# A change to a kernel

A Trainium2 kernel in raw Bass. Each change is traced through the code before it is run; then its result is given, and at the end why.

## The inputs

From the reference program:

~~~python
D_MODEL = 1024
BATCH = 1
SEQ = 1024
DEPTH = 1
DEC_BATCH = 8
DEC_SEQ = 8
PAST_LEN = 2048
PAGE_SIZE = 128
D_SSM = D_MODEL // 2
SSM_GROUP = 16
N_SSM_GROUPS = D_SSM // SSM_GROUP
SSM_STATE = 64
D_ATT = D_MODEL - D_SSM
HEAD_DIM = 64
N_HEADS = D_ATT // HEAD_DIM
N_KV_HEADS = 4
Q_PER_KV = N_HEADS // N_KV_HEADS
N_IDX_HEADS = 4
IDX_DIM = 64
TOPK_KEYS = 256
Q_BLOCK = 128
N_EXPERTS = 64
TOP_K_EXPERTS = 6
D_EXPERT = 256
ROUTED_SCALE = 2.5
MOE_BLOCK = 128
ALPHA = (2 * DEPTH) ** 0.25
BETA = (8 * DEPTH) ** -0.25
LN_EPS = 1e-5
DT_MIN = 1e-3
DT_MAX = 1e-1
IN_SIZES = (D_SSM, N_HEADS * HEAD_DIM, N_KV_HEADS * HEAD_DIM, N_KV_HEADS * HEAD_DIM,
            N_IDX_HEADS * IDX_DIM, IDX_DIM, N_IDX_HEADS)
kernel_name = 'hymba_s5_dsa_moe_decode_step'
~~~

The reference program's inputs, by name, type and shape:

~~~text
x_prompt: float32 [1, 1024, 1024]
x_sample: float32 [8, 8, 1024]
c_prompt: float32 [1, 1024]
c_sample: float32 [8, 1024]
cache_k: float32 [1, 160, 128, 4, 64]
cache_v: float32 [1, 160, 128, 4, 64]
cache_kidx: float32 [1, 160, 128, 64]
state_ssm_re: float32 [1, 8, 32, 64]
state_ssm_im: float32 [1, 8, 32, 64]
page_table: int32 [8, 16]
w_ada: float32 [1, 1024, 6144]
b_ada: float32 [1, 6144]
w_in: float32 [1, 1024, 1860]
ssm_a_re: float32 [1, 32, 64]
ssm_a_im: float32 [1, 32, 64]
ssm_log_dt: float32 [1, 32]
ssm_b_re: float32 [1, 32, 64, 16]
ssm_b_im: float32 [1, 32, 64, 16]
ssm_c_re: float32 [1, 32, 16, 64]
ssm_c_im: float32 [1, 32, 16, 64]
ssm_d: float32 [1, 512]
w_glu: float32 [1, 512, 512]
b_glu: float32 [1, 512]
g_ssm_out: float32 [1, 512]
g_att_out: float32 [1, 512]
w_out: float32 [1, 1024, 1024]
ln1_g: float32 [1, 1024]
ln1_b: float32 [1, 1024]
w_router: float32 [1, 1024, 64]
b_router: float32 [1, 64]
w_e1: float32 [1, 64, 1024, 256]
w_e3: float32 [1, 64, 1024, 256]
w_e2: float32 [1, 64, 256, 1024]
w_s1: float32 [1, 1024, 256]
w_s3: float32 [1, 1024, 256]
w_s2: float32 [1, 256, 1024]
ln2_g: float32 [1, 1024]
ln2_b: float32 [1, 1024]
~~~

## The kernel

This version passes the check below. Parts that the changes do not touch are left out, as marked.

~~~python
from contextlib import ExitStack
import numpy as np
import concourse.bass as bass
from concourse import mybir
from concourse.alu_op_type import AluOpType as ALU
ACT = mybir.ActivationFunctionType
F32 = mybir.dt.float32
BF16 = mybir.dt.bfloat16
I32 = mybir.dt.int32
U16 = mybir.dt.uint16
AX = mybir.AxisListType.X
P = 128
D = 1024
KD = D // P
# ... lines 15 to 40 left out
LANES, QUEUES = P // SUB, 6
TRIOS = QUEUES // LANES
TURNS = -(-(TOK * TOPE // SUB + EXPERTS) // QUEUES)
STEPS = TURNS * TRIOS
SLOTS = STEPS * P
FETCHES = EXPERTS + QUEUES
SPLIT = P // QUEUES * QUEUES
ROWS = (TILES + 1) * P
TRASH = ROWS
ACC = TRASH + P
NEG = -1e30
HELD = []
def new_sem(nc, name):
    HELD.append(nc.alloc_semaphore(name))
    return HELD[-1]
# ... lines 56 to 61 left out
        self.sem, self.n = sem, 0
# ... lines 63 to 66 left out
def make_constants(nc, cst):
    with ExitStack() as ctx:
        made = new_sem(nc, "constants_made")
        block = ctx.enter_context(nc.Block())
        @block.gpsimd
        def _(pool):
            nc.gpsimd.memset(cst["ident"][:], 0.0).then_inc(made, 1)
# ... lines 74 to 76 left out
            nc.gpsimd.affine_select(out=cst["ident"][:], in_=cst["ident"][:], pattern=[[-1, P]],
# ... lines 78 to 83 left out
def ada_phase(nc, cst, psum, a, scr, modT, cf, hT, w_next, w_land, mod_out):
    NR = 1 + NB
    LANES, LBANKS, RING, XR, XB = 4, 3, 2, 2, 3
    XG = 2 * TILES + 1
    with ExitStack() as ctx:
        def sb(name, shape, dt=F32):
            return ctx.enter_context(nc.sbuf_tensor(name, shape, dt))
        def sem(name):
            return new_sem(nc, name)
# ... lines 93 to 95 left out
        wa = sb("wa", [P, RING, 6 * D])
# ... lines 97 to 100 left out
        w_in = [sem(f"wa_in{i}") for i in range(RING)]
# ... lines 102 to 108 left out
        def _(sp):
            def load_wa(k):
                sp.dma_start(wa[:, k % RING], a["w_ada"][0].rearrange("(p k) n -> p k n", k=KD)[:, k]
                             ).then_inc(w_in[k % RING], 16)
# ... lines 113 to 133 left out
            for k in range(RING, KD):
                sp.wait_ge(mod_ps, k - RING + 1)
# ... lines 136 to 198 left out
        def _(pe):
            ident = cst["ident"]
            def mod_rows(k):
                pe.wait_ge(w_in[k % RING], 16 * (k // RING + 1))
                for b in range(LBANKS):
                    for l in range(LANES):
                        n = LANES * b + l
                        mm = pe.matmul(psum[32 * l:32 * l + 32, 1 + b, :], cT[:, k],
                                       wa[:, k % RING, n * 512:(n + 1) * 512], start=(k == 0), stop=(k == KD - 1))
                mm.then_inc(mod_ps, 1)
            def turn_x(t):
                pe.wait_ge(x_land[t % XR], 16 * (t // XR + 1))
                for c in range(2 if t < TILES else 1):
# ... lines 212 to 215 left out
                    if t < TILES:
                        for j in range(4):
                            mm = pe.transpose(bank[:, j * P:(j + 1) * P], xt[:, t % XR, 4 * c + j:D:KD], ident[:])
                    else:
                        for k in range(KD):
                            mm = pe.transpose(bank[:, k * NS:(k + 1) * NS], xt[0:NS, t % XR, k:D:KD],
                                              ident[0:NS, 0:NS])
                    mm.then_inc(x_ps, 1)
            pe.wait_ge(silu_done, 2)
            for k in range(KD):
                mm = pe.transpose(psum[:, 0, k * NR:(k + 1) * NR], c_sig[:, k:D:KD], ident[0:NR, 0:NR])
            mm.then_inc(cT_ps, 1)
            pe.wait_ge(cT_sb, 2)
            for k in range(RING):
# ... lines 230 to 232 left out
            for k in range(RING, KD):
# ... lines 234 to 237 left out
            for q in range(NQ):
                mm = pe.transpose(psum[:, 7, q * PAIRS:(q + 1) * PAIRS], z["rows"][:, q], ident[0:PAIRS, 0:PAIRS])
# ... lines 240 to 242 left out
            for l, bank in enumerate((4, 5, 6, 0)):
                rows = slice(32 * l, 32 * l + NR)
                for k in range(KD):
                    mm = pe.matmul(psum[64 * (l % 2):64 * (l % 2) + 64, bank, k * NR:(k + 1) * NR],
                                   mod[rows, 0, k:512:KD], ident[rows, 32 * l:32 * l + NR], start=True, stop=True)
            mm.then_inc(mT_ps, 1)
def project_phase(nc, cst, psum, a, o, modT, act_t, hT, w, w_land, mod_out):
    H_DVE = 5
    with ExitStack() as ctx:
        def sb(name, shape, dt=F32):
            return ctx.enter_context(nc.sbuf_tensor(name, shape, dt))
        def sem(name):
            return new_sem(nc, name)
# ... lines 256 to 332 left out
        def _(pe):
            for g, (kind, i, c) in enumerate(groups):
# ... lines 335 to 359 left out
                if kind == "krow":
# ... lines 361 to 363 left out
                    for b in range(2):
                        mm = pe.transpose(bank[0:n, b * P:(b + 1) * P], act_t["kT"][:, b, first:first + n],
                                          cst["ident"][:])
                    mm.then_inc(ps_full, 1)
                    continue
                if kind == "ki":
                    if i == 0:
                        wait_read(pe, max(j for j, x in enumerate(groups) if x[0] == "vk"))
                    for t in range(i, min(i + 4, TILES + 1)):
                        n = tokens(t)[1]
                        for half in range(2):
                            mm = pe.matmul(bank[IDX * half:IDX * half + IDX, (t - i) * P:(t - i) * P + n],
                                           vk[0:n, t, C_KI - C_V:C_WI - C_V], cst["ident"][0:n, 0:n],
# ... lines 377 to 395 left out
def ssm_row_buffers(nc, ctx):
    def sb(name, shape, dt=F32):
        return ctx.enter_context(nc.sbuf_tensor(name, shape, dt))
# ... lines 399 to 402 left out
    z |= {n: new_sem(nc, "rows_" + n) for n in ("landed", "sin_in", "sin_out", "made", "ps", "read")}
    return z
def ssm_rows(nc, dve, chain, z):
# ... lines 406 to 418 left out
    def exp(out, x, n):
        magic, ln_hi = 12582912.0, 0.693145751953125
        ln_lo = float(np.log(2.0) - ln_hi)
        r, kk, acc, ki = e1[:, 0:n], e2[:, 0:n], e3[:, 0:n], ei[:, 0:n]
# ... lines 423 to 426 left out
        ts(acc, r, 1 / 40320.0, 1 / 5040.0, ALU.mult, ALU.add)
        for c in (720.0, 120.0, 24.0, 6.0, 2.0, 1.0, 1.0):
            tt(acc, acc, r, ALU.mult)
            ts(acc, acc, 1 / c, None, ALU.add)
        ts(ki, kk, 127.0, 8388608.0, ALU.add, ALU.mult)
        tt(out, acc, ki.bitcast(F32), ALU.mult)
# ... lines 433 to 490 left out
def ssm_tables_phase(nc, cst, psum, a, o, t, s):
    M = PAIRS
    with ExitStack() as ctx:
        def sb(name, shape, dt=F32):
            return ctx.enter_context(nc.sbuf_tensor(name, shape, dt))
        def sem(name):
            return new_sem(nc, name)
# ... lines 498 to 648 left out
        def _(pe):
            ident = cst["ident"]
            pe.wait_ge(c_land, 32)
            for i in range(2):
                for q in range(4):
                    for g in range(2):
                        sel = ident[:].rearrange("p (m g i) -> p m g i", g=2, i=GCH)[:, :, g]
# ... lines 656 to 665 left out
            for i in range(2):
                for q in range(4):
                    if i:
                        pe.wait_ge(wt_read, q + 1)
                    for m in range(4):
                        mm = pe.transpose(psum[:, 4 + q, m * P:(m + 1) * P],
                                          wz[:, i, 4 * q + m].rearrange("p s j -> p (s j)"), ident[:])
# ... lines 673 to 682 left out
def ssm_input_phase(nc, cst, psum, t, s):
    with ExitStack() as ctx:
        def sb(name, shape, dt=F32):
            return ctx.enter_context(nc.sbuf_tensor(name, shape, dt))
        def sem(name):
            return new_sem(nc, name)
# ... lines 689 to 716 left out
        def _(pe):
            for q in range(8):
                for g in range(4):
                    mm = pe.transpose(psum[:, q, g * P:(g + 1) * P],
                                      t["u"][:, 4 * q + g].rearrange("p s j -> p (s j)"), cst["ident"][:])
# ... lines 722 to 724 left out
            for g in range(GROUPS):
                mm = pe.transpose(psum[:, 0, g * NB:(g + 1) * NB], us_g[:, g].rearrange("p s j -> p (s j)"),
                                  cst["ident"][0:NB, 0:NB])
            mm.then_inc(ps_full, 1)
def ssm_scan_phase(nc, cst, psum, a, o, scr, t, s):
    M, QM = PAIRS, 4
    with ExitStack() as ctx:
        def sb(name, shape, dt=F32):
            return ctx.enter_context(nc.sbuf_tensor(name, shape, dt))
        def sem(name):
            return new_sem(nc, name)
# ... lines 736 to 849 left out
        def _(pe):
            uc = s["uc"]
            pe.wait_ge(h0_land, 32)
            for i in range(2):
                mm = pe.transpose(psum[:, i, 0:P], h0[:, i], cst["ident"][:])
# ... lines 855 to 903 left out
            for i in range(2):
                pe.transpose(psum[0:M, 0, i * P:(i + 1) * P], hx[:, i, :, CH], cst["ident"][:])
                mm = pe.transpose(psum[:, 1, i * P:(i + 1) * P], hf[:, i].rearrange("p b m -> p (b m)"),
                                  cst["ident"][:])
# ... lines 908 to 911 left out
def index_phase(nc, cst, psum, a, t, x):
    TURN, SETS = 4, NB // 4
    with ExitStack() as ctx:
        def sb(name, shape, dt=F32):
            return ctx.enter_context(nc.sbuf_tensor(name, shape, dt))
        def sem(name):
            return new_sem(nc, name)
        KR = 3
# ... lines 920 to 967 left out
        def _(pool):
            def weights(i):
                if i - 2 > EARLY[-1]:
                    pool.wait_ge(acc_ps, 2 * (last_of[i - 2] - first) + 2)
                for h in range(IH):
                    nc.gpsimd.tensor_scalar(dw[:, i % 2, h], cst["ident"][:], wis[:, i, h:h + 1], None, ALU.mult
# ... lines 974 to 981 left out
            def gather_keys(b):
                nc.gpsimd.indirect_dma_start(
                    out=kx[:, b % KR].rearrange("p k d -> p (k d)"), out_offset=None,
                    in_=a["cache_kidx"][0].rearrange("n (r k) d -> (n r) (k d)", r=8),
                    in_offset=bass.IndirectOffsetOnAxis(ap=gidx[:, b:b + 1], axis=0)).then_inc(kx_land[b % KR], 16)
# ... lines 987 to 1068 left out
        def _(dve):
            def seq(ins):
                dve.wait_ge(chain.sem, chain.did(ins))
            def weigh(n):
                i, c0, c1 = chunks[n]
                acc = psc[:, score_off(i) + c0:score_off(i) + c1]
                for h in range(IH):
                    dve.wait_ge(r_made, 2 * n + h // 2 + 1)
                    if h == 0:
                        ins = nc.vector.tensor_scalar(acc, relu[:, 0, 0:c1 - c0], wis[:, i, 0:1], None, ALU.mult)
                    else:
                        dve.wait_ge(r_used, IH * n + h)
                        ins = nc.vector.scalar_tensor_tensor(acc, relu[:, h, 0:c1 - c0], wis[:, i, h:h + 1], acc,
# ... lines 1082 to 1149 left out
        def _(pe):
# ... lines 1151 to 1172 left out
            pe.transpose(psum[0:IH, 7, 0:NS], t["kiwi"][0:NS, TILES, IDX:], cst["ident"][0:NS, 0:NS]
# ... lines 1174 to 1187 left out
            def turn_keys(b, q):
# ... lines 1189 to 1191 left out
                for j in range(4):
                    mm = pe.transpose(psum[:, 7, j * P:(j + 1) * P],
                                      kx[:, b % KR, 8 * q + 2 * j:8 * q + 2 * j + 2].rearrange("p k d -> p (k d)"),
                                      cst["ident"][:])
# ... lines 1196 to 1314 left out
def sign_buffers(nc, ctx, name, rows):
    g = {n: ctx.enter_context(nc.sbuf_tensor(f"{name}_{n}", [rows, w], F32)) for n, w in (
        ("nb", 2), ("least", 1), ("sum", 1), ("over", 1), ("cnt", 1), ("want", 1), ("ge", 1), ("thr", 1), ("tlo", 1))}
    return g | {n: new_sem(nc, name + "_" + n) for n in ("keys_ready", "counted", "compared", "stepped")}
# ... lines 1319 to 1346 left out
    def sb(name, shape, dt=F32):
        return ctx.enter_context(nc.sbuf_tensor(name, shape, dt))
# ... lines 1349 to 1355 left out
def prompt_attention_phase(nc, cst, psum, t, x, att):
# ... lines 1357 to 1360 left out
    RING = 4
    parts = [(n, c, min(c + 4, i + 1)) for n, (i, h) in enumerate(steps) for c in range(0, i + 1, 4)]
    first_part = [min(g for g, p in enumerate(parts) if p[0] == n) for n in range(len(steps))] + [len(parts)]
    with ExitStack() as ctx:
        def sb(name, shape, dt=F32):
            return ctx.enter_context(nc.sbuf_tensor(name, shape, dt))
        def sem(name):
            return new_sem(nc, name)
        sm = sb("sm", [P, RING, SEQ])
# ... lines 1370 to 1400 left out
        def _(dve):
            def largest(n):
# ... lines 1403 to 1405 left out
                if n >= RING:
                    dve.wait_ge(pt_ps, first_part[n - RING + 1])
                nc.vector.tensor_tensor_reduce(
                    sm[:, n % RING, 0:w], score_banks(n)[:, 0:w],
# ... lines 1410 to 1454 left out
        def _(act):
            def exps(n):
# ... lines 1457 to 1459 left out
                nc.scalar.activation(sm[:, n % RING, 0:w], sm[:, n % RING, 0:w], ACT.Exp, bias=nmx[:, col:col + 1],
# ... lines 1461 to 1473 left out
        def _(pe):
# ... lines 1475 to 1491 left out
            def transposes(n):
                pe.wait_ge(p_made, n + 1)
                for g in range(first_part[n], first_part[n + 1]):
# ... lines 1495 to 1497 left out
                    for c in range(c0, c1):
                        mm = pe.transpose(psum[:, 4 + g % 2, (c - c0) * P:(c - c0 + 1) * P],
                                          sm[:, n % RING, c * P:(c + 1) * P], cst["ident"][:])
# ... lines 1501 to 1519 left out
def sample_attention_phase(nc, cst, psum, a, scr, t, x):
# ... lines 1521 to 1536 left out
    with ExitStack() as ctx:
        def sb(name, shape, dt=F32):
            return ctx.enter_context(nc.sbuf_tensor(name, shape, dt))
        def sem(name):
            return new_sem(nc, name)
# ... lines 1542 to 1565 left out
        def _(pool):
            def gather(dst, src, land, b):
                nc.gpsimd.indirect_dma_start(
                    out=dst[:, b % LN].rearrange("p k d -> p (k d)"), out_offset=None,
                    in_=a[src][0].rearrange("n (r k) h d -> (n r) (k h d)", r=8),
                    in_offset=bass.IndirectOffsetOnAxis(ap=x["gidx"][:, b:b + 1], axis=0)
# ... lines 1572 to 1630 left out
        def _(dve):
# ... lines 1632 to 1642 left out
            nc.vector.tensor_copy(rep[:], cst["ident"][0:NS, 0:NS].rearrange("r (b t) -> r b t", b=NB)
# ... lines 1644 to 1696 left out
        def _(pe):
            def transposes(g):
# ... lines 1699 to 1701 left out
                if kind == "k":
                    if j == 0:
                        pe.wait_ge(k_land[b % LN], 16 * (b // LN + 1))
                    for k in range(2):
                        for m in range(2):
                            mm = pe.transpose(psum[:, BANKS[g % 4], (2 * k + m) * P:(2 * k + m + 1) * P],
                                              kc[:, b % LN, 2 * j + k, m * P:(m + 1) * P], cst["ident"][:])
                else:
                    pe.wait_ge(p_made, b + 1)
                    if j < PG - 1:
                        for k in range(4):
                            mm = pe.transpose(psum[:, BANKS[g % 4], k * P:(k + 1) * P],
                                              pr[:, (4 * j + k) * P:(4 * j + k + 1) * P], cst["ident"][:])
                    else:
                        mm = pe.transpose(psum[0:NT, BANKS[g % 4], 0:P], pr[:, PAST:], cst["ident"][:])
# ... lines 1717 to 1768 left out
def out_buffers(nc, room):
    w = {"wo": room.take(KD, D), "wr": room.take(KD, EXPERTS), "lg": room.take(D), "lb": room.take(D)}
    w |= {n: room.take(2, D) for n in ("g1", "sc2", "sh2")}
    w |= {n: new_sem(nc, n) for n in ("wo_land", "mod_land")}
# ... lines 1773 to 1784 left out
def mix_phase(nc, cst, psum, a, scr, t, att, mixT, w_next):
    NTL = TILES + 1
    KH = D_SSM // P
    with ExitStack() as ctx:
        def sb(name, shape, dt=F32):
            return ctx.enter_context(nc.sbuf_tensor(name, shape, dt))
        def sem(name):
            return new_sem(nc, name)
# ... lines 1793 to 1906 left out
        def _(pe):
            ident = cst["ident"]
            for i in range(NTL + 1):
                if i < NTL:
# ... lines 1911 to 1914 left out
                    for k in range(KH):
                        mm = pe.transpose(psum[:, i % 2, k * P:k * P + r], ssm_rows(i)[:, k:D_SSM:KH],
                                          ident[0:r, 0:r])
# ... lines 1918 to 1928 left out
            for g in range(2 * NTL):
# ... lines 1930 to 1935 left out
                for k in range(KH):
                    mm = pe.transpose(psum[:, 4 + g % 4, k * P:k * P + r], src[:, k:D_SSM:KH], ident[0:r, 0:r])
                mm.then_inc(m_ps, 1)
def out_phase(nc, cst, psum, a, scr, mixT, aff, w, w_next):
    NTL = TILES + 1
    with ExitStack() as ctx:
        def sb(name, shape, dt=F32):
            return ctx.enter_context(nc.sbuf_tensor(name, shape, dt))
        def sem(name):
            return new_sem(nc, name)
# ... lines 1946 to 1950 left out
        h2 = sb("h2", [P, 2, D])
# ... lines 1952 to 1959 left out
        hT_ps, hT_act, aff_ps, aff_made = (sem(n) for n in ("hT_ps", "hT_act", "aff_ps", "aff_made"))
# ... lines 1961 to 1974 left out
        def _(sp):
# ... lines 1976 to 1984 left out
            for name in ("h2", "acc"):
                sp.dma_start(scr[name][SEQ + NS:TRASH], zero[0:NS]).then_inc(z_out, 16)
                sp.dma_start(scr[name][TRASH:ACC], zero[:]).then_inc(z_out, 16)
            for i in range(ACC // P):
                sp.dma_start(scr["acc"][ACC + i * P:ACC + (i + 1) * P], zero[:]).then_inc(z_out, 16)
# ... lines 1990 to 1992 left out
        def _(pool):
            nc.gpsimd.memset(zero[:], 0.0).then_inc(zero_made, 1)
            pool.wait_ge(mod_land, 16 * (3 * (1 + NB) + 3))
            for i in range(NTL):
# ... lines 1997 to 2006 left out
                pool.dma_start(scr["h2"][i * P:i * P + r], h2[0:r, i % 2]).then_inc(h2_out[i % 2], 16)
# ... lines 2008 to 2012 left out
        def _(act):
            for i in range(NTL + 1):
                if i >= 1:
                    j = i - 1
                    r = rows_of(j)
                    for q in range(2):
                        act.wait_ge(hT_ps, 2 * j + q + 1)
                        nc.scalar.copy(mixT[:, 4 * q:4 * q + 4, cols_of(j)],
                                       psum[:, 4 + q, :].rearrange("p (k c) -> p k c", k=4)[:, :, 0:r]
                                       ).then_inc(hT_act, 1)
# ... lines 2023 to 2033 left out
        def _(dve):
# ... lines 2035 to 2037 left out
            for s, r in ((0, P), (1, NS)):
                seq(nc.vector.tensor_scalar(sc2[0:r, s], sc2[0:r, s], 1.0, None, ALU.add))
                seq(nc.vector.tensor_tensor(h2[0:r, s], sc2[0:r, s], lb[0:r], ALU.mult))
                nc.vector.tensor_tensor(sh2[0:r, s], sh2[0:r, s], h2[0:r, s], ALU.add)
                seq(nc.vector.tensor_tensor(sc2[0:r, s], sc2[0:r, s], lg[0:r], ALU.mult))
            for i in range(NTL):
# ... lines 2044 to 2067 left out
                seq(nc.vector.tensor_tensor(h2[0:r, i % 2], xri, sc2[0:r, s], ALU.mult))
                nc.vector.tensor_tensor(h2[0:r, i % 2], h2[0:r, i % 2], sh2[0:r, s], ALU.add).then_inc(h2_made, 1)
# ... lines 2070 to 2072 left out
        def _(pe):
# ... lines 2074 to 2084 left out
            def affinity(i):
                r = rows_of(i)
                pe.wait_ge(hT_act, 2 * i + 2)
# ... lines 2088 to 2094 left out
            for i in range(NTL):
# ... lines 2096 to 2101 left out
                for q in range(2):
                    if i >= 1:
                        pe.wait_ge(hT_act, 2 * (i - 1) + q + 1)
                    for k in range(4):
                        mm = pe.transpose(psum[:, 4 + q, k * P:k * P + r], h2[0:r, i % 2, 4 * q + k:D:KD],
                                          cst["ident"][0:r, 0:r])
# ... lines 2108 to 2115 left out
T_EXP, T_QUEUE, T_FREE, T_LAND, T_STEPS, T_FETCHES, T_LEN = (
    0, FETCHES, 2 * FETCHES, 3 * FETCHES, 3 * FETCHES + 2 * STEPS, 3 * FETCHES + 2 * STEPS + 1,
    3 * FETCHES + 2 * STEPS + 2)
def fetch_up(sp, a, wx, e, q, land):
    dst = wx[:, bass.ds(q, 1), :].rearrange("p o f -> p (o f)")
    for j, name in enumerate(("w_e1", "w_e3")):
        sp.dma_start(dst[:, j * KD * FE:(j + 1) * KD * FE],
                     a[name][0, bass.ds(e, 1)].rearrange("o (p k) f -> p (o k f)", k=KD)).then_inc(land, 16)
def fetch_down(sp, a, wx, e, q, land):
    dst = wx[:, bass.ds(q, 1), :].rearrange("p o f -> p (o f)")
    sp.dma_start(dst[:, 2 * KD * FE:],
                 a["w_e2"][0, bass.ds(e, 1)].rearrange("o (p k) n -> p (o k n)", k=2)).then_inc(land, 16)
# ... lines 2128 to 2147 left out
def route_phase(nc, cst, psum, a, scr, mixT, aff, r, w_shared):
    NTL = TILES + 1
    NE = NTL * EXPERTS
    with ExitStack() as ctx:
        def sb(name, shape, dt=F32):
            return ctx.enter_context(nc.sbuf_tensor(name, shape, dt))
        def sem(name):
            return new_sem(nc, name)
# ... lines 2156 to 2162 left out
        step_hot = [flat_dense[:, 2 * NTL * P:2 * NTL * P + 2 * NTL * STEPS].rearrange("p (t c) -> p t c", t=NTL),
                    sb("step_hot", [P, NTL, 2 * STEPS])[:]]
# ... lines 2165 to 2173 left out
        filled, empty, empty_at = sb("filled", [P, STEPS]), sb("empty", [P, STEPS]), sb("empty_at", [P, 1])
# ... lines 2175 to 2179 left out
        upto_i, upto = sb("upto_i", [P, STEPS], I32), sb("r_upto", [P, STEPS])
        rank_i, ranks = sb("rank_i", [P, FETCHES], I32), sb("r_ranks", [P, FETCHES])
        length, queue, turn, sub = sb("r_length", [P, 1]), sb("r_queue", [P, 1]), sb("r_turn", [P, 2]), sb("r_sub", [P, 2])
        e_at, e_was, change, rank = (sb("r_" + n, [P, 2]) for n in ("e_at", "e_was", "change", "rank"))
        want = sb("r_want", [P, 2, 3])
        number, key, key_at, nb_at = (
            sb("r_number", [P, EXPERTS]), sb("r_key", [P, EXPERTS]), sb("r_key_at", [P, 1]), sb("r_nb_at", [P, 1]))
        more, spread = sb("r_more", [EXPERTS, EXPERTS]), sb("r_spread", [EXPERTS, P])
        junk_e, junk_t = sb("junk_e", [P, EXPERTS]), sb("junk_t", [P, TURNS])
        seen, picked = sb("r_seen", [P, 2, STEPS]), sb("r_picked", [P, 2, FETCHES])
        cum, odd, odd_i = sb("r_cum", [1, STEPS]), sb("r_odd", [1, STEPS]), sb("odd_i", [1, STEPS], I32)
        total, trio, lane, run = (sb("r_" + n, [P, 1]) for n in ("total", "trio", "lane", "run"))
        cuts, span = sb("r_cuts", [P, QUEUES - 1]), sb("r_span", [P, 1])
        place, place_q, place_r = (sb("r_" + n, [P, TOPE, NTL]) for n in ("place", "place_q", "place_r"))
        iota_made, aff_sig = sem("iota_made"), sem("aff_sig")
        up_ps, silu, hid_made, hT_ps, hT_made, dn_ps, y_read = (sem(n) for n in (
            "sh_up", "sh_silu", "sh_hid", "sh_hT", "sh_hTm", "sh_dn", "sh_y"))
        y_out = [sem(f"sh_out{i}") for i in range(2)]
        sel_made, cnt_ps, tab_made, hot_made, placed = (sem(n) for n in (
# ... lines 2199 to 2205 stand in the diff
        @block.sync
        def _(sp):
            def fetch(rank):
                e = sp.value_load(tab[0:1, T_EXP + rank:T_EXP + rank + 1], min_val=0, max_val=EXPERTS - 1)
                fetch_up(sp, a, r["wx"], e, rank, wx_land[rank % 2])
                fetch_down(sp, a, r["wx"], e, rank, w2_land[rank % 2])
            sp.wait_ge(tab_made, 1)
            for rank in range(PRE):
                if rank >= 1:
                    sp.wait_ge(wx_land[(rank - 1) % 2], 32 * ((rank + 1) // 2))
                    sp.wait_ge(w2_land[(rank - 1) % 2], 16 * ((rank + 1) // 2))
                fetch(rank)
        @block.gpsimd
        def _(pool):
            nc.gpsimd.iota(tok_i[:], pattern=[[P, NTL]], base=0, channel_multiplier=1)
            nc.gpsimd.iota(part_i[:], pattern=[[0, 1]], base=0, channel_multiplier=1)
            nc.gpsimd.iota(six_i[:], pattern=[[QUEUES, TURNS]], base=0, channel_multiplier=0)
# ... lines 2223 to 2228 stand in the diff
            nc.scalar.activation(aff[:], aff[:], ACT.Sigmoid).then_inc(aff_sig, 1)
            def silu_of(i):
                n = tile_rows(i)
                act.wait_ge(up_ps, i + 1)
                if i >= 2:
                    act.wait_ge(hid_made, i - 1)
                nc.scalar.activation(sa[0:n, i % 2], psum[0:n, i % 2, 0:FE], ACT.Silu).then_inc(silu, 1)
            silu_of(0)
            for i in range(NTL):
                n = tile_rows(i)
                if i + 1 < NTL:
                    silu_of(i + 1)
                act.wait_ge(hT_ps, i + 1)
                if i >= 2:
                    act.wait_ge(dn_ps, i - 1)
                nc.scalar.copy(hidT[:, i % 2, :, 0:n], psum[:, 2, 0:2 * P].rearrange(
# ... lines 2245 to 2250 left out
                act.dma_start(scr["acc"][i * P:i * P + n], ysh[0:n, i % 2]).then_inc(y_out[i % 2], 16)
# ... lines 2252 to 2254 left out
        def _(dve):
# ... lines 2256 to 2266 left out
            nc.vector.memset(aff[NS:P, TILES], 0.0).then_inc(aff_clear, 1)
# ... lines 2268 to 2279 left out
            nc.vector.tensor_scalar(empty_at[:], part_f[:], float(TRASH + 1), None, ALU.add)
# ... lines 2281 to 2344 left out
            diag = cst["ident"][0:EXPERTS, 0:EXPERTS]
# ... lines 2346 to 2394 left out
            nc.vector.tensor_copy(cum[:], psum[0:1, 7, 8:8 + STEPS])
# ... lines 2396 to 2420 left out
            def hot(k):
                rh, sh = row_hot[k % 2], step_hot[k % 2]
                shape, wide = [P, NTL, P], [P, NTL, STEPS]
# ... lines 2424 to 2427 left out
                seq(nc.vector.tensor_tensor(sh[:, :, 0:STEPS], rows[:, 0:STEPS].unsqueeze(1).broadcast_to(wide),
                                            step_at[:, k].unsqueeze(2).broadcast_to(wide), ALU.is_equal))
                seq(nc.vector.tensor_tensor(sh[:, :, STEPS:], sh[:, :, 0:STEPS],
                                            choice[:, 1, k].unsqueeze(2).broadcast_to(wide), ALU.mult))
                nc.vector.tensor_tensor(sh[:, :, 0:STEPS], sh[:, :, 0:STEPS],
# ... lines 2433 to 2437 left out
            nc.vector.tensor_copy(tab[0:1, T_FETCHES:T_FETCHES + 1], cum[:, STEPS - 1:STEPS])
# ... lines 2439 to 2441 left out
            seq(nc.vector.tensor_scalar(cum[:], cum[:], 8.0, None, ALU.mult))
            nc.vector.tensor_copy(tab[0:1, T_LAND + STEPS:T_LAND + 2 * STEPS], cum[:])
            nc.vector.scalar_tensor_tensor(tab[0:1, T_LAND:T_LAND + STEPS], odd[:], 16.0, cum[:], ALU.mult, ALU.add)
            hot(1)
            dve.wait_ge(pick_ps, 1)
            nc.vector.tensor_copy(tab[0:1, 0:3 * FETCHES], psum[0:1, 7, P:P + 3 * FETCHES]).then_inc(tab_made, 1)
            hidden(6)
            hot(2)
            hot(3)
            hidden(7)
            hot(4)
            hot(5)
            hidden(8)
            nc.vector.memset(r["slot_tok"][:, STEPS:], 0)
            dve.wait_ge(placed, TOPE)
            nc.vector.tensor_copy(r["slot_gate"][:], psum[:, 6, STEPS:2 * STEPS])
# ... lines 2458 to 2464 stand in the diff
            def up(i):
                n = tile_rows(i)
                if i >= 2:
                    pe.wait_ge(hid_made, i - 1)
                for k in range(KD):
                    mm = pe.matmul(psum[0:n, i % 2, :], mixT[:, k, tile_cols(i)], w13[:, k],
                                   start=(k == 0), stop=(k == KD - 1))
                mm.then_inc(up_ps, 1)
            up(0)
            for i in range(NTL):
                n = tile_rows(i)
                if i + 1 < NTL:
                    up(i + 1)
                if i == 0:
                    pe.wait_ge(sel_made, 1)
                    main = sel[:, 0:TILES].rearrange("p t e -> p (t e)")
# ... lines 2481 to 2488 left out
                if i == 2:
# ... lines 2490 to 2493 left out
                    pe.matmul(psum[0:1, 7, 8:8 + STEPS], change[0:SPLIT, 0:1], seen[0:SPLIT, 0],
                              start=True, stop=False)
                    pe.matmul(psum[0:1, 7, 8:8 + STEPS], change[0:SPLIT, 1:2], seen[0:SPLIT, 1],
# ... lines 2497 to 2505 left out
                if i >= 6:
                    for k in (2 * (i - 6), 2 * (i - 6) + 1):
                        pe.wait_ge(hot_made, k + 1)
                        for t in range(NTL):
                            m = tile_rows(t)
                            mm = pe.matmul(psum[:, 6, 0:2 * STEPS], row_hot[k % 2][0:m, t], step_hot[k % 2][0:m, t],
# ... lines 2512 to 2516 left out
                for k in range(2):
                    mm = pe.transpose(psum[:, 2, k * P:k * P + n], hid[0:n, i % 2, k:FE:2], cst["ident"][0:n, 0:n])
                mm.then_inc(hT_ps, 1)
                pe.wait_ge(hT_made, i + 1)
                if i >= 1:
                    pe.wait_ge(y_read, i)
                for c in range(2):
                    for k in range(2):
                        mm = pe.matmul(psum[0:n, 4 + c, :], hidT[:, i % 2, k, 0:n], w2[:, k, c * 512:(c + 1) * 512],
                                       start=(k == 0), stop=(k == 1))
                mm.then_inc(dn_ps, 1)
def expert_phase(nc, cst, psum, a, scr, r, w_next):
    UNROLL, RING = 2 * TRIOS, 3
    with ExitStack() as ctx:
        def sb(name, shape, dt=F32):
            return ctx.enter_context(nc.sbuf_tensor(name, shape, dt))
# ... lines 2533 to 2545 stand in the diff
                             "x_dn", "x_y_dve", "x_y_act", "x_added"))
        block = ctx.enter_context(nc.Block())
        def load(eng, place, least, most):
            return eng.value_load(tab[0:1, bass.ds(place, 1)], min_val=least, max_val=most)
        def blocks(eng, body):
            n = load(eng, T_STEPS, 0, STEPS)
            with eng.Fori(0, STEPS // UNROLL) as turn:
                for j in range(UNROLL):
                    b = UNROLL * turn + j
                    with eng.If(b < n):
                        body(b, j, turn, n)
        @block.sync
        def _(sp):
            for rank in range(PRE, QUEUES):
                e = load(sp, T_EXP + rank, 0, EXPERTS - 1)
# ... lines 2561 to 2565 left out
            with sp.Fori(QUEUES // 2, FETCHES // 2) as turn:
                for m in range(2):
                    rank = 2 * turn + m
                    with sp.If(rank < count):
                        e = load(sp, T_EXP + rank, 0, EXPERTS - 1)
                        q = load(sp, T_QUEUE + rank, 0, QUEUES - 1)
                        free = load(sp, T_FREE + rank, LANES, 2 * STEPS)
                        sp.wait_ge(w_land[m], 32 * turn)
                        sp.wait_ge(up_ps, free)
                        fetch_up(sp, a, wx, e, q, w_land[m])
                        sp.wait_ge(w2_land[m], 16 * turn)
                        sp.wait_ge(dn_ps, free)
                        fetch_down(sp, a, wx, e, q, w2_land[m])
            load_final(sp, a, scr, w_next)
        @block.gpsimd
        def _(pool):
            def gather_index(b, j):
# ... lines 2583 to 2602 stand in the diff
                gather_index(b + RING, ahead)
                pool.wait_ge(idx_put, 4 * b + 4)
                pause()
                with pool.If(b + RING < n):
                    gather(ahead)
                pool.wait_ge(added, 16 * b + 32)
                nc.gpsimd.tensor_copy(si[:, j % 2:j % 2 + 1], r["slot_add"][:, bass.ds(b, 1)]).then_inc(idx_put, 1)
                pool.wait_ge(idx_put, 4 * b + 6)
                pool.wait_ge(y_dve, b + 2)
                pool.wait_ge(y_act, b + 2)
                pause()
                nc.gpsimd.indirect_dma_start(
                    out=scr["acc"], out_offset=bass.IndirectOffsetOnAxis(ap=si[:, j % 2:j % 2 + 1], axis=0),
                    in_=y[:, j % 2], in_offset=None, compute_op=ALU.add).then_inc(added, 16)
            blocks(pool, body)
            n = load(pool, T_STEPS, 0, STEPS)
            pool.wait_ge(added, 16 * n + 32)
# ... lines 2620 to 2624 left out
        def _(act):
# ... lines 2626 to 2629 left out
            read_hT(act, nc.scalar.copy, 1, 1, 0, hT_act)
            read_hT(act, nc.scalar.copy, 1, 2, 1, hT_act)
            silu_of(0, 1)
            def body(b, j, turn, n):
                par = j % 2
                act.wait_ge(hidT_ps, b + 2)
                nc.scalar.copy(hidT[:].rearrange("p k c -> p (k c)"), psum[:, 4, 0:2 * P]).then_inc(hidT_made, 1)
                with act.If(b + 1 < n):
                    silu_of(1 - par, b + 2)
                with act.If(b + 2 < n):
                    read_hT(act, nc.scalar.copy, 1, b + 3, par, hT_act)
                act.wait_ge(dn_ps, LANES * b + 2 * LANES)
                act.wait_ge(added, 16 * b + 16)
                nc.scalar.activation(y[:, par, 0:512], psum[:, 5, :], ACT.Copy,
                                     scale=r["slot_gate"][:, bass.ds(b, 1)]).then_inc(y_act, 1)
            blocks(act, body)
        @block.vector
        def _(dve):
            def hidden(par, done):
# ... lines 2649 to 2655 stand in the diff
            hidden(0, 1)
            def body(b, j, turn, n):
                par = j % 2
                with dve.If(b + 2 < n):
                    read_hT(dve, nc.vector.tensor_copy, 0, b + 3, par, hT_dve)
                with dve.If(b + 1 < n):
                    dve.wait_ge(hidT_ps, b + 2)
                    hidden(1 - par, b + 2)
                dve.wait_ge(dn_ps, LANES * b + 2 * LANES)
                dve.wait_ge(added, 16 * b + 16)
                nc.vector.tensor_scalar(y[:, par, 512:D], psum[:, 6, :], r["slot_gate"][:, bass.ds(b, 1)], None,
                                        ALU.mult).then_inc(y_dve, 1)
            blocks(dve, body)
        @block.tensor
# ... lines 2670 to 2676 stand in the diff
                odd = load(pe, T_LAND + STEPS + b, 16, 16 * FETCHES)
                pe.wait_ge(w_land[0], 2 * even)
                pe.wait_ge(w_land[1], 2 * odd)
                pe.wait_ge(hT_dve, b + 1)
                pe.wait_ge(hT_act, b + 1)
                for k in range(KD):
                    for l, at in enumerate(lanes):
                        w13 = wx[:, LANES * trio + l, 0:2 * KD * FE].rearrange("p (j k f) -> p j k f", j=2, k=KD)
                        mm = pe.matmul(psum[at, 2 + par, :].rearrange("p (j f) -> p j f", j=2), hT[:, par, k, at],
                                       w13[:, :, k], start=(k == 0), stop=(k == KD - 1))
                        if k == KD - 1:
                            mm.then_inc(up_ps, 1)
            pe.wait_ge(hg_land[0], 16)
            first = turn_rows(0)
            first[0].then_inc(hidT_ps, 1)
# ... lines 2692 to 2702 stand in the diff
                odd = load(pe, T_LAND + STEPS + b, 16, 16 * FETCHES)
                with pe.If(b + 1 < n):
                    up(b + 1, (j + 1) % TRIOS, 1 - par)
                pe.wait_ge(hid_made, b + 1)
                for k in range(2):
                    mm = pe.transpose(psum[:, 4, k * P:(k + 1) * P], hid[:, k:FE:2], cst["ident"][:])
                mm.then_inc(hidT_ps, 1)
                with pe.If(b + 2 < n):
                    after = j + 2
                    pe.wait_ge(hg_land[after % RING], 16 * (UNROLL // RING) * turn + 16 * (after // RING + 1))
                    turn_rows(after % RING)[-1].then_inc(hT_ps, 1)
                pe.wait_ge(hidT_made, b + 1)
                pe.wait_ge(y_dve, b + 1)
                pe.wait_ge(y_act, b + 1)
                pe.wait_ge(w2_land[0], even)
                pe.wait_ge(w2_land[1], odd)
# ... lines 2719 to 2727 left out
def final_buffers(nc, ctx):
    def sb(name, shape):
        return ctx.enter_context(nc.sbuf_tensor(name, shape, F32))
    return {"g2": sb("g2", [P, 2, D]), "lg": sb("lg2", [P, D]), "lb": sb("lb2", [P, D]),
            "land": new_sem(nc, "f_mod")}
# ... lines 2733 to 2738 left out
def final_phase(nc, cst, psum, a, o, scr, w):
    NTL = TILES + 1
    with ExitStack() as ctx:
        def sb(name, shape, dt=F32):
            return ctx.enter_context(nc.sbuf_tensor(name, shape, dt))
        def sem(name):
            return new_sem(nc, name)
# ... lines 2746 to 2756 left out
        def _(sp):
            for i in range(NTL):
                n = tile_rows(i)
                for l in range(LANES):
                    at = l * ACC + i * P
                    sp.dma_start(f[l][0:n, i], scr["acc"][at:at + n]).then_inc(f_land[i], 16)
# ... lines 2763 to 2771 left out
        def _(pe):
            for i in range(NTL):
# ... lines 2774 to 2777 left out
                for c in range(2):
                    for l in range(LANES):
                        mm = pe.matmul(psum[0:n, 2 * (i % 4) + c, :], cst["ident"][0:n, 0:n],
# ... lines 2781 to 2828 left out
def hymba_step(nc, a, o):
    scr = {}
    HELD.clear()
    def dram(name, shape, dt=F32):
        scr[name] = nc.dram_tensor("scr_" + name, shape, dt).ap()
# ... lines 2834 to 2838 left out
    dram("h2", (TRASH + P, D))
    dram("acc", (LANES * ACC, D))
    with ExitStack() as ctx:
        def sb(name, shape, dt=F32):
            return ctx.enter_context(nc.sbuf_tensor(name, shape, dt))
        psum = ctx.enter_context(nc.psum_tensor("psum", [P, 8, 512], F32))
        cst = {"ident": sb("ident", [P, P]), "ones": sb("ones", [P, P]), "before": sb("before", [P, P])}
# ... lines 2846 to 2853 left out
        w_land = [new_sem(nc, n) for n in ("w_u_land", "w_land")]
        mod_out = new_sem(nc, "mod_out")
        ada_phase(nc, cst, psum, a, scr, modT, cf, hT, w_in, w_land, mod_out)
        with ExitStack() as mixers:
# ... lines 2858 to 2860 left out
            t = {"u": sbm("u", [P, GROUPS, LC, GCH]), "us": sbm("us", [P, D_SSM]),
                 "spare": att[:].rearrange("p t c -> p (t c)"), "rows_out": new_sem(nc, "rows_out")}
            with ExitStack() as projected:
# ... lines 2864 to 2867 left out
                t |= {"v": t["vk"][:, :, 0:KVH * HD], "kiwi": t["vk"][:, :, KVH * HD:],
                      "krow": t["spare"][:, 0:(TILES + 1) * KVH * HD].rearrange("p (t c) -> p t c", t=TILES + 1)}
                project_phase(nc, cst, psum, a, o, modT, t, hT, w_in, w_land, mod_out)
                w_ctx.close()
                with ExitStack() as ssm:
                    def sbs(name, shape, dt=F32):
                        return ssm.enter_context(nc.sbuf_tensor(name, shape, dt))
                    s = {"toep": sbs("toep", [P, GROUPS, LC, GCH]), "wT": sbs("ssm_wT", [P, 2, PAIRS, P]),
                         "ca": sbs("ssm_ca", [P, 2, PAIRS, LC, GCH]), "rot": sbs("rot", [P, 2, PAIRS, CH]),
                         "r8": sbs("r8", [P, PAIRS]), "a8": sbs("a8", [P, 2, PAIRS]), "spare": t["spare"], "cf": cf,
# ... lines 2878 to 2880 left out
                    s["uc"] = t["spare"][:, 0:GROUPS * CHS].rearrange("p (g c) -> p g c", g=GROUPS)
# ... lines 2882 to 2885 left out
                     "pbias": sbp("pbias", [P, score_off(TILES)], BF16), "sbias": sbp("sbias", [NS, KEYS], BF16)}
                with ExitStack() as scores:
                    x["psc"] = scores.enter_context(nc.sbuf_tensor("psc", [P, score_off(TILES)], F32))
                    x["ssc"] = scores.enter_context(nc.sbuf_tensor("ssc", [NS, KEYS], F32))
                    x["find"] = search_buffers(nc, scores)
                    index_phase(nc, cst, psum, a, t, x)
                    prompt_attention_phase(nc, cst, psum, t, x, att)
                sample_attention_phase(nc, cst, psum, a, scr, t, x)
            clear_sems(nc)
            wx = mix_ctx.enter_context(nc.sbuf_tensor("wx", [P, QUEUES, WLEN], F32, side="right"))
            w_out = out_buffers(nc, Room(wx, 0, PRE * WLEN))
            room = Room(wx, PRE * WLEN, QUEUES * WLEN)
            mixT, w_shared = room.take(KD, TOK), shared_buffers(room)
            mix_phase(nc, cst, psum, a, scr, t, att, mixT, w_out)
        aff = sb("aff", [P, TILES + 1, EXPERTS])
        out_phase(nc, cst, psum, a, scr, mixT, aff, w_out, w_shared)
# ... lines 2902 to 2907 stand in the diff
        w_final = final_buffers(nc, ctx)
        expert_phase(nc, cst, psum, a, scr, r, w_final)
        mix_ctx.close()
        final_phase(nc, cst, psum, a, o, scr, w_final)
    return scr
_INS = ["x_prompt", "x_sample", "c_prompt", "c_sample", "cache_k", "cache_v", "cache_kidx", "state_ssm_re",
        "state_ssm_im", "page_table", "w_ada", "b_ada", "w_in", "ssm_a_re", "ssm_a_im", "ssm_log_dt",
        "ssm_b_re", "ssm_b_im", "ssm_c_re", "ssm_c_im", "ssm_d", "w_glu", "b_glu", "g_ssm_out", "g_att_out",
        "w_out", "ln1_g", "ln1_b", "w_router", "b_router", "w_e1", "w_e3", "w_e2", "w_s1", "w_s3", "w_s2",
        "ln2_g", "ln2_b"]
_OUTS = [("y_prompt", (1, SEQ, D)), ("y_sample", (NB, NT, D)),
         ("k_prompt", (1, 1, SEQ, KVH, HD)), ("v_prompt", (1, 1, SEQ, KVH, HD)), ("ki_prompt", (1, 1, SEQ, IDX)),
         ("re_prompt", (1, 1, GROUPS, STATES)), ("im_prompt", (1, 1, GROUPS, STATES)),
         ("k_sample", (1, NB, NT, KVH, HD)), ("v_sample", (1, NB, NT, KVH, HD)), ("ki_sample", (1, NB, NT, IDX)),
         ("re_sample", (1, NB, GROUPS, STATES)), ("im_sample", (1, NB, GROUPS, STATES))]
def kernel(**inputs):
# ... lines 2924 to 2936 left out
~~~

## The check

Each version is built for the chip and then run in the instruction-level simulator with its race detector on. The run must end, and the outputs must be finite and agree with the reference within bounds. A version can fail by a data race, a semaphore race, a deadlock, NaN or inf, wrong values, a read of memory that it has not written, or a refusal by the build. The simulator fills memory that was never written with NaN and refuses most reads of bytes that still belong to an earlier tile.

## Change 1, to the kernel above

~~~diff
--- before.py
+++ after.py
@@ -2199,7 +2199,7 @@
             "chosen", "cnt_ps", "steer_made", "hot_made", "placed"))
         more_made, exc_ps = sem("more_made"), sem("exc_ps")
         change_made, rank_ps, pick_made, pick_ps = (sem(n) for n in ("change_made", "rank_ps", "pick_made", "pick_ps"))
-        aff_clear = sem("aff_clear")
+        aff_clear, rows0_clear, slots_made = sem("aff_clear"), sem("rows0_clear"), sem("slots_made")
         tab, wx_land, w2_land = r["tab"], r["wx_land"], r["w2_land"]
         chain = Chain(sem("route_chain"))
         block = ctx.enter_context(nc.Block())
@@ -2223,6 +2223,13 @@
             nc.gpsimd.iota(upto_i[:], pattern=[[LANES, STEPS]], base=LANES - 1, channel_multiplier=0)
             nc.gpsimd.iota(rank_i[:], pattern=[[1, FETCHES]], base=0, channel_multiplier=0)
             nc.gpsimd.iota(row_i[:], pattern=[[1, P]], base=0, channel_multiplier=0).then_inc(iota_made, 1)
+            nc.gpsimd.memset(r["rows0"][:], 0.0).then_inc(rows0_clear, 1)
+            pool.wait_ge(rows0_clear, 1)
+            pool.wait_ge(slots_made, 1)
+            nc.gpsimd.indirect_dma_start(
+                out=r["rows0"][:], out_offset=None, in_=scr["h2"],
+                in_offset=bass.IndirectOffsetOnAxis(ap=r["slot_tok"][:, 0:1], axis=0),
+                bounds_check=TRASH - 1, oob_is_err=False).then_inc(r["rows0_land"], 16)
         @block.scalar
         def _(act):
             act.wait_ge(aff_clear, 1)
@@ -2458,7 +2465,7 @@
             seq(nc.vector.tensor_copy(filled[:], psum[:, 6, 0:STEPS]))
             seq(nc.vector.tensor_scalar(empty[:], filled[:], 0.0, empty_at[:], ALU.is_equal, ALU.mult))
             seq(nc.vector.scalar_tensor_tensor(filled[:], filled[:], -1.0, empty[:], ALU.add, ALU.add))
-            nc.vector.tensor_copy(r["slot_tok"][:, 0:STEPS], filled[:])
+            nc.vector.tensor_copy(r["slot_tok"][:, 0:STEPS], filled[:]).then_inc(slots_made, 1)
             nc.vector.tensor_scalar(r["slot_add"][:], filled[:], lane_at[:], None, ALU.add)
         @block.tensor
         def _(pe):
@@ -2533,13 +2540,15 @@
         def sem(name):
             return new_sem(nc, name)
         wx, w_land, w2_land, tab = r["wx"], r["wx_land"], r["w2_land"], r["tab"]
-        hg = sb("hg", [P, RING, D])
+        hg_rest = sb("hg", [P, RING - 1, D])
+        hg = [r["rows0"][:]] + [hg_rest[:, j] for j in range(RING - 1)]
         hT = sb("hT_x", [P, 2, KD, P])
         sa, hid, hidT = sb("sa_x", [P, 2, FE]), sb("hid_x", [P, FE]), sb("hidT_x", [P, 2, P])
         y = sb("y_x", [P, 2, D])
         gi, si = sb("gather_idx", [P, RING], I32), sb("add_idx", [P, 2], I32)
-        spare = sb("spare_x", [P, 4])
-        hg_land = [sem(f"hg_land{i}") for i in range(RING)]
+        spare, seed = sb("spare_x", [P, 2]), sb("seed_x", [P, 4])
+        spare_clear = sem("spare_clear")
+        hg_land = [r["rows0_land"]] + [sem(f"hg_land{i}") for i in range(1, RING)]
         idx_put, hg_clear = sem("idx_put"), sem("hg_clear")
         hT_ps, hT_dve, hT_act, up_ps, silu, hid_made, hidT_ps, hidT_made, dn_ps, y_dve, y_act, added = (
             sem(n) for n in ("x_hT", "x_hT_dve", "x_hT_act", "x_up", "x_silu", "x_hid", "x_hidT_ps", "x_hidT",
@@ -2583,20 +2592,21 @@
                 nc.gpsimd.tensor_copy(gi[:, j:j + 1], r["slot_tok"][:, bass.ds(b, 1)]).then_inc(idx_put, 1)
             def gather(j):
                 nc.gpsimd.indirect_dma_start(
-                    out=hg[:, j], out_offset=None, in_=scr["h2"],
+                    out=hg[j], out_offset=None, in_=scr["h2"],
                     in_offset=bass.IndirectOffsetOnAxis(ap=gi[:, j:j + 1], axis=0),
                     bounds_check=TRASH - 1, oob_is_err=False).then_inc(hg_land[j], 16)
             def pause():
                 nc.gpsimd.tensor_tensor(spare[:, 1:2], spare[:, 0:1], spare[:, 0:1], ALU.add).then_inc(idx_put, 1)
-            for c in range(2):
-                pool.dma_start(spare[:, 2 * c:2 * c + 2], scr["acc"][TRASH:TRASH + P, 0:2]).then_inc(added, 16)
             for j in range(RING):
                 gather_index(j, j)
+            nc.gpsimd.memset(spare[:], 0.0).then_inc(spare_clear, 1)
+            pool.wait_ge(spare_clear, 1)
             pool.wait_ge(idx_put, RING)
-            pool.wait_ge(added, 32)
             pool.wait_ge(hg_clear, 1)
-            for j in range(RING):
+            for j in range(1, RING):
                 gather(j)
+            for c in range(2):
+                pool.dma_start(seed[:, 2 * c:2 * c + 2], scr["acc"][TRASH:TRASH + P, 0:2]).then_inc(added, 16)
             def body(b, j, turn, n):
                 ahead = j % RING
                 pool.wait_ge(hT_ps, b + 1)
@@ -2649,7 +2659,7 @@
                 dve.wait_ge(silu, done)
                 nc.vector.tensor_tensor(hid[:], sa[:, par], psum[:, 2 + par, FE:2 * FE], ALU.mult
                                         ).then_inc(hid_made, 1)
-            nc.vector.memset(hg[:].rearrange("p r d -> p (r d)"), 0.0).then_inc(hg_clear, 1)
+            nc.vector.memset(hg_rest[:].rearrange("p r d -> p (r d)"), 0.0).then_inc(hg_clear, 1)
             nc.vector.memset(y[:, 0, 512:D], 0.0).then_inc(y_dve, 1)
             read_hT(dve, nc.vector.tensor_copy, 0, 1, 0, hT_dve)
             read_hT(dve, nc.vector.tensor_copy, 0, 2, 1, hT_dve)
@@ -2670,7 +2680,7 @@
         def _(pe):
             lanes = [slice(l * SUB, (l + 1) * SUB) for l in range(LANES)]
             def turn_rows(j):
-                return [pe.transpose(psum[:, k // 4, k % 4 * P:(k % 4 + 1) * P], hg[:, j, k:D:KD], cst["ident"][:])
+                return [pe.transpose(psum[:, k // 4, k % 4 * P:(k % 4 + 1) * P], hg[j][:, k:D:KD], cst["ident"][:])
                         for k in range(KD)]
             def up(b, trio, par):
                 even = load(pe, T_LAND + b, 16, 16 * FETCHES)
@@ -2692,11 +2702,9 @@
             first[1].then_inc(dn_ps, LANES)
             first[2].then_inc(up_ps, LANES)
             first[-1].then_inc(hT_ps, 2)
+            up(0, 0, 0)
             pe.wait_ge(hg_land[1], 16)
-            pe.wait_ge(hT_dve, 1)
-            pe.wait_ge(hT_act, 1)
             turn_rows(1)[-1].then_inc(hT_ps, 1)
-            up(0, 0, 0)
             def body(b, j, turn, n):
                 par = j % 2
                 even = load(pe, T_LAND + b, 16, 16 * FETCHES)
@@ -2902,6 +2910,7 @@
         clear_sems(nc)
         r = {"wx": wx, "tab": sb("tab", [1, T_LEN], I32), "slot_tok": sb("slot_tok", [P, P], I32),
              "slot_add": sb("slot_add", [P, STEPS], I32), "slot_gate": sb("slot_gate", [P, STEPS]),
+             "rows0": sb("rows0", [P, D]), "rows0_land": new_sem(nc, "rows0_land"),
              "wx_land": [new_sem(nc, f"wx_land{i}") for i in range(2)],
              "w2_land": [new_sem(nc, f"w2_land{i}") for i in range(2)]}
         route_phase(nc, cst, psum, a, scr, mixT, aff, r, w_shared)
~~~

### Trace

1. Hunks in order.
 - Route semaphores `rows0_clear` and `slots_made` are added.
 - Route pool: memset of `rows0`, two waits, then an indirect gather into `rows0` with offsets `slot_tok[:, 0:1]`, incrementing `rows0_land` by 16.
 - Route vector: the `slot_tok` copy now increments `slots_made`.
 - Expert buffers: `hg` becomes a list of `rows0` and two slices of `hg_rest`. `spare` shrinks to [P, 2], `seed` [P, 4] and `spare_clear` are new, and `hg_land[0]` is `rows0_land`.
 - Expert pool: `spare` is memset, gathers run for j = 1, 2 only, the two DMAs that increment `added` move after them into `seed`, and `pool.wait_ge(added, 32)` is gone.
 - Vector: memset of `hg_rest`. PE: `hg[j][:, k:D:KD]`; `up(0, 0, 0)` moves ahead of `turn_rows(1)`, and two waits are removed.
 - `r` gains `rows0` and `rows0_land`.

2. Is the route gather's input ready? The offsets come from `tensor_copy(r["slot_tok"][:, 0:STEPS], filled[:]).then_inc(slots_made, 1)`, and pool waits for 1. The other write, `memset(r["slot_tok"][:, STEPS:], 0)`, touches other columns. `scr["h2"]` is written in `out_phase` from phase-local buffers; its closing waits are left out, and the old expert gather relied on the same completion. The memset of `rows0` is closed by `pool.wait_ge(rows0_clear, 1)`.

3. Could empty slots leave NaN? An empty slot has filled 0, so it becomes 0 - 1 + TRASH + 1 + p = TRASH + p. That is above `bounds_check=TRASH - 1`, so the row is skipped and stays at the memset's zero. For j = 1, 2 the vector memset covers all of `hg_rest`, and pool waits `hg_clear`.

4. Does pool's wait in route form a cycle? Pool's iotas, with `iota_made`, precede the wait. Vector needs nothing from pool after them, as far as printed. No cycle.

5. Does `rows0_land` survive to the expert phase? `clear_sems(nc)` stands before `r` is built, and none stands between route and expert. PE's `wait_ge(hg_land[0], 16)` is met by the route gather. The next use of slot 0 is j = 1, after = 3, turn 0: the wait is 0 + 16 * 2 = 32, met by pool's `gather(0)` in body 0. Counts agree. The in-flight gather touches `rows0`, `slot_tok` and `scr["h2"]`, all of which outlive route.

6. Is `rows0` overwritten too early in body 0? Pool waits `hT_ps` >= 1, and `first[-1].then_inc(hT_ps, 2)` comes after all eight transposes of row set 0. For b = 1, hT_ps >= 2 alone does not cover `turn_rows(1)`. Pool has passed `y_dve` >= 2 in body 0, however, which needs `dn_ps` from PE's body 0, issued after `turn_rows(1)`. Closed by `pool.wait_ge(y_dve, b + 2)`.

7. Do the `idx_put` counts still hold? Three index copies give 3. Body 0: copy 4 (wait 4), pause 5, si 6 (wait 6), pause 7. Body 1: copy 8 (wait 8). The spare memset uses its own semaphore. `gi[:, 0]` has no reader before body 0.

8. PE reorder: `turn_rows(1)` overwrites banks 0 and 1, which vector and scalar read for set 0. The removed waits on `hT_dve` and `hT_act` stand inside `up(0,0,0)` as `pe.wait_ge(hT_dve, b + 1)` with b = 0, now earlier in PE's order. `up` writes bank 2. Scalar's second `read_hT` needs `turn_rows(1)`, which needs `up(0)` and pool's gather for j = 1; `up(0)` needs the first read and weights. No cycle and no bank conflict.

9. `spare`: `pause` reads column 0, written by the memset, and `wait_ge(spare_clear, 1)` closes it. `seed` is never read. Pool's last wait, `16 * n + 32`, covers its DMAs before the buffer is freed. Body 0's accumulate follows `wait_ge(added, 32)`, so the read of the acc TRASH rows is ordered before it.

10. Who else waits on `added`? Scalar and vector each do `wait_ge(added, 16 * b + 16)`, which is 16 at b = 0. Before the change, both seed DMAs had landed before any gather was issued, because pool waited for 32. Scalar's body 0 needs `dn_ps`, hence PE, hence gathered rows, so it came after `added` = 32 and the wait for 16 was settled.

11. Does that order remain? Row set 0 comes from route. Sets 1 and 2 are gathered before the seeds are issued, and nothing waits for the seeds until pool's body 0. So scalar and vector can reach `wait_ge(added, 16)` with both seed DMAs in flight on one semaphore. The Trainium skill's DMA page says each DMA's 16 increments arrive from engines finishing independently, and that with two in flight on one semaphore the first threshold can be filled by the other's increments. Value 16 may be 8 + 8. Nothing in the code orders seed 0 before seed 1.

12. Later trips: b = 1 waits 32, and scatter 0 is issued only after pool saw 32, so only the seeds meet it. b = 2 waits 48, and scatter 1 follows pool's own wait for 48. Only the b = 0 wait is ambiguous. Elsewhere the code avoids this shape: `sp.wait_ge(w_land[m], 32 * turn)` stands before each refetch on that semaphore. The ambiguous wait guards no data at b = 0, since y has no earlier scatter, so values would stay right; the fault lies in the semaphore.

13. Space: route grows by 4 KiB for `rows0`, while expert is nearly unchanged (12 KiB of rows before and after, plus 8 bytes). `wx` takes a large share, but the route total cannot be formed from the printed lines. Operands are legal: pool touches only SBUF, and the offsets are int32 [P, 1].

14. Weighing: data order, counts, PSUM and initialisation close. The removed `wait_ge(added, 32)` leaves the b = 0 wait for 16 open to increments of two concurrent DMAs. The forecast is a semaphore race there, with the residual chance that the detector takes same-queue DMAs as ordered; unseen space in route is a lesser risk.

Verdict before the run: it fails with a semaphore race (chance of passing: 36 in 100).

### Result

The version failed with a semaphore race.

~~~text
SemaphoreRace: Activation (I-11964) waits for semaphore $148 x_added >= 16, which can be met by Pool (I-9830) (incremented it to 16) and also by Pool (I-9831) (incremented it to 32): on hardware the wait may pass after either.
~~~

## Trying a fix

Step 11 found it. Activation's wait for `added` >= 16 is its b = 0 wait; Pool's I-9830 and I-9831 are likely the two seed DMAs. The second must be issued only after `added` reaches 16, which also settles vector's equal wait.

~~~diff
--- before.py
+++ after.py
@@ -2607,4 +2607,6 @@
                 gather(j)
             for c in range(2):
+                if c:
+                    pool.wait_ge(added, 16)
                 pool.dma_start(seed[:, 2 * c:2 * c + 2], scr["acc"][TRASH:TRASH + P, 0:2]).then_inc(added, 16)
             def body(b, j, turn, n):
~~~

The increment to 32 now follows the complete first 16, so scalar and vector cannot pass on it alone. Each scatter already follows pool's wait for `16 * b + 32`. Counts and buffers stay as they were. Pool's new wait depends only on its own earlier DMA, so it adds no cycle, and gathers 1 and 2 are already issued. The remaining risk is a second fault behind this one, such as the reordered PE start or the gather that crosses phases. Chance of passing: 85 in 100.

The patched version passed the check.

The run confirms that ordering the two seed DMAs removes the race; the patched version was not run on a chip. The patch removes the reported race and keeps the change. It gives up the overlap of the seeds, and pool's `gather(0)` in body 0 now waits for the first one. Seeding before `gather(1)` with the old wait for 32 would also do, but would hold that gather back.

## Why change 1 failed

The Trainium skill's DMA page gives the rule: the engines finish independently, so two DMAs in flight on one semaphore can fill each other's count. An increment that a wait did not count is safe when it is ordered after the wait, or after the increments that the wait counted; the second seed's increment was ordered after neither. The removed `pool.wait_ge(added, 32)` did not order the two seeds against each other. It kept scalar and vector from reaching their b = 0 waits before both seeds had landed, because every gather came after it.

On a chip the early wait guards nothing: at b = 0 no scatter has read `y`, `seed` has no reader, and pool waits for 32 before the first scatter. Only the checker objects.

The trace in hindsight. The forecast was right. Step 11 decided it, after step 10 had found what used to settle the count; both hold. Step 12's count holds too: b = 1 waits for 32, and pool issues scatter 0 only after `added` reached 32, so that wait has no second supplier. The result settles step 14's doubt for this wait, whether the detector takes the increments of these two same-queue DMAs on `added` as ordered: it does not. That the simulator ran settles the space doubt of step 13 for this build. Step 2 rested partly on the left-out end of `out_phase`; the patched version's pass bears it out for the simulator. Vector's equal wait, `dve.wait_ge(added, 16 * b + 16)`, had the same exposure but was not reported.

To carry over. When a change removes or moves a wait for the total of several DMAs on one semaphore, check each other engine's wait for a smaller count: the removed wait may have been all that kept two DMAs in flight from both being able to meet it.
